# A change to a kernel

A Trainium2 kernel in Tile. Each change is traced through the code before it is run; then its result is given, and at the end why.

## The inputs

From the reference program:

~~~python
D_MODEL = 1024
BATCH = 1
SEQ = 1024
DEPTH = 2
GRID_W = 64
N_HEADS = 16
HEAD_DIM = D_MODEL // N_HEADS
NA_ROWS = 8
NA_COLS = 16
NA_QCOLS = NA_COLS
NA_KCOLS = 2 * NA_COLS
GQA_KV_HEADS = 4
GQA_GROUP = N_HEADS // GQA_KV_HEADS
Q_BLOCK = 128
ROPE_THETA = 10000.0
ROPE_PAIRS = HEAD_DIM // 4
N_GROUPS = 4
EXPERTS_PER_GROUP = 8
N_EXPERTS = N_GROUPS * EXPERTS_PER_GROUP
TOP_K = 2
D_EXPERT = D_MODEL // 2
MOE_BLOCK = 128
N_MIXERS = 2
N_NA_LAYERS = (DEPTH + 1) // 2
N_GQA_LAYERS = DEPTH // 2
DEEPNORM_ALPHA = (2 * DEPTH) ** 0.25
DEEPNORM_BETA = (8 * DEPTH) ** -0.25
ADA_INIT = 0.2
LN_EPS = 1e-5
RMS_EPS = 1e-6
DEPTH_2 = 1
CHUNK = 64
MLA_WIDTH = D_MODEL // 2
MLA_V_DIM = 64
MLA_HEADS = MLA_WIDTH // MLA_V_DIM
MLA_QK_NOPE = 64
MLA_QK_ROPE = 32
MLA_Q_RANK = D_MODEL // 4
MLA_KV_RANK = D_MODEL // 8
GDN_WIDTH = D_MODEL // 4
GDN_HEAD_DIM = 64
GDN_HEADS = GDN_WIDTH // GDN_HEAD_DIM
GDN_CONV = 4
POOL_WIDTH = D_MODEL - MLA_WIDTH - GDN_WIDTH
POOL_GROUPS = 4
def setup_inputs(seed=0):
    out = dict(first_inputs(seed))
    for name, value in second_inputs(seed + 1).items():
        if name != "x":
            out[name + "_2"] = value
    return out
def setup_inputs(seed=0):
    import zlib
    import numpy as np
    out = dict(_drawn_inputs(seed))
    spreads = {}
    factors = {'ada_b': 3.514,
     'na_rpb': 5.571,
     'gqa_q_norm': 8.0,
     'gqa_k_norm': 8.0,
     'moe_b_group': 5.332,
     'moe_b_expert': 4.68,
     'mla_q_norm_2': 8.0,
     'mla_kv_norm_2': 7.638,
     'gdn_a_log_2': 3.067,
     'gdn_out_norm_2': 19.689,
     'pool_scale_2': 10.57,
     'router_b_group_2': 28.07,
     'router_b_expert_2': 6.434}
    for name, (base, spread) in spreads.items():
        noise = np.random.default_rng([zlib.crc32(name.encode()), seed]).standard_normal(out[name].shape)
        drawn = base * np.exp(spread * noise) if base else spread * noise
        out[name] = __import__('jax').numpy.asarray(drawn.astype(out[name].dtype))
    for name, factor in factors.items():
        out[name] = (out[name] * factor).astype(out[name].dtype)
    return out
~~~

## The kernel

This version passes the check below. Parts that the changes do not touch are left out, as marked.

~~~python
import math
from contextlib import ExitStack
from itertools import chain, count, cycle, islice
import numpy as np
import concourse.bass as bass
import concourse.tile as tile
from concourse import mybir
F32 = mybir.dt.float32
F32R = mybir.dt.float32r
BF16 = mybir.dt.bfloat16
I32 = mybir.dt.int32
U32 = mybir.dt.uint32
# ... lines 13 to 17 left out
IOA = bass.IndirectOffsetOnAxis
P = 128
T = 1024
D = 1024
NT = T // P
NK = D // P
# ... lines 24 to 58 left out
    same = j[:, None] // 64 == j[None] // 64
# ... lines 60 to 79 left out
def run(*gens):
    for g in gens:
        for _ in g:
            pass
# ... lines 84 to 87 left out
    for i, _ in enumerate(main):
# ... lines 89 to 94 left out
def together(gens, n, apart):
    gens, live, wait = list(gens), [], 0
    while gens or live:
        wait -= 1
        if gens and len(live) < n and wait <= 0:
            live.append(gens.pop(0))
            wait = apart
        live = [g for g in live if next(g, live) is not live]
# ... lines 103 to 110 left out
class K:
# ... lines 112 to 116 left out
        self.es = ExitStack()
        self.groups = {}
    def pool(self, name, bufs=1, space=None, es=None, side=None):
        kw = {} if space is None else dict(space=space)
        if side:
            kw["side"] = side
        if space is None:
            kw["reuse_waits"] = "tile"
        return (es or self.es).enter_context(self.tc.tile_pool(name=name, bufs=bufs, **kw))
    def dram(self, name, shape, dt=F32):
        return self.dpool.tile(list(shape), dt, name=name)
    def psum(self, es=None):
        self.ps = self.pool("ps", space=PSUM, es=es)
# ... lines 130 to 162 left out
    def feature_major(self, src, t, scol, bcol, hh, hl, pool):
# ... lines 164 to 166 left out
        for g in range(2):
            tp = self.ps.tile([P, 4, P], F32, name="tp", bufs=2)
# ... lines 169 to 180 left out
    def condition(self, c, name):
        t = self.col(self.cp, c[0], name)
        ins = self.nc.scalar.activation(t, t, AF.Silu)
        return t, ins
    def first_rows(self, x, ca, w, b, scol, bcol, hh, hl, q, r, closed):
        nc, ps = self.nc, self.ps
        bt = self.col(q, b[0:2 * D], "bt")
        o = ps.tile([P, 16], F32, name="O", bufs=1)
# ... lines 189 to 200 left out
        def column(n):
            acc = q.tile([P, 512], F32, name="acc", bufs=2)
# ... lines 203 to 217 left out
        def parts(t, g):
            tp, y = f.pop((t, g)), r.tile([P, 4, P], F32, name="fm", bufs=6)
# ... lines 220 to 254 left out
    def modulation(self, ca, w, b, mod, first, last, pool):
# ... lines 256 to 258 left out
        tiles = []
        def load():
            if todo:
                n, k = todo.pop(0)
                s = slice(n * 512, (n + 1) * 512)
                W = pool.tile([P, 512], F32, name="mw", bufs=MWB)
# ... lines 265 to 272 left out
        def total(acc, n):
            for _ in range(LATE):
                yield
            W = taken()
# ... lines 277 to 282 left out
        late = iter(())
        for _ in range(MWB - 1):
            load()
        for n in range(first, last):
            acc = pool.tile([P, 512], F32, name="macc", bufs=2)
            for k in range(NK):
                next(late, None)
                W = taken()
# ... lines 291 to 295 left out
                if k and self.side == "vector":
                    nc.vector.scalar_tensor_tensor(acc, W, ca[:, k:k + 1], acc, op0=ALU.mult, op1=ALU.add)
                elif k:
                    nc.gpsimd.tensor_add(acc, acc, W)
                yield
            run(late)
            late = total(acc, n)
        for _ in late:
            yield
    def load_out(self, lay, moe, queue):
        R = moe.R_out
        pool = moe.raw[-1]
        for j in lay.order[len(R):len(R) + (3 if len(moe.raw) == 1 else 1)]:
            R.append(pool.tile([P, 2, D], F32, name="R"))
            moe.last = queue.dma_start(R[-1], lay.w_o[j * 256:(j + 1) * 256].rearrange("(k p) f -> p k f", p=P))
        moe.out_loaded = moe.last
    def load_first(self, moe, queue, after):
        with self.tc.issue_after(after.ins):
            for _ in range(3):
                moe.load(queue)
        return moe.last
    def mixer_out(self, lay, x, ot, x1, h2, hi, pool, first, moe, done):
        nc, ps = self.nc, self.ps
        W, parts, live = {}, {}, []
        order = lay.order
# ... lines 321 to 323 left out
        def load(t):
            o = first.tile([P, NK, P], F32, name="o", bufs=2)
# ... lines 326 to 328 left out
            parts[t] = [o] + [first.tile([P, NK, P], F32R, name=n, bufs=2) for n in ("oh", "ol")]
        X0 = first.tile([P, D], F32, name="x", bufs=2)
        weights()
        with ExitStack() if lay.l == 1 else self.tc.issue_after(moe.out_loaded.ins):
            load(0)
            ins = nc.sync.dma_start(X0, x[0:P])
        late = len(moe.R_out) < 4
        if late:
            with self.tc.issue_after(ins.ins):
                self.load_out(lay, moe, nc.sync)
            ins = moe.last
# ... lines 340 to 346 stand in the diff
        nc.vector.tensor_add(B, B, t1)
# ... lines 348 to 354 stand in the diff
        def low(t, k=slice(0, NK)):
            o, oh, ol = parts[t]
            nc.vector.tensor_sub(ol[:, k], o[:, k], oh[:, k].bitcast(F32))
        rw, rb, cols = rt[0], rt[1], rt[4]
        a, c = cols[:, 2], cols[:, 3]
        ab = pool.tile([P, NK], F32, name="rab")
        nc.vector.scalar_tensor_tensor(ab, a, 1.0, cols[:, 1], op0=ALU.add, op1=ALU.mult)
        nc.vector.tensor_add(c, c, ab)
        nc.vector.scalar_tensor_tensor(a, a, 1.0, cols[:, 0], op0=ALU.add, op1=ALU.mult)
        wide = lambda v: v.unsqueeze(2).to_broadcast([P, NK, 36])
        nc.vector.tensor_mul(rw[:, 1], rw[:, 0], wide(c))
        nc.vector.tensor_mul(rw[:, 0], rw[:, 0], wide(a))
        sums = pool.tile([P, 2, 36], F32, name="rsum")
        def router_sums():
            p = ps.tile([P, 2, 36], F32, name="O", bufs=1)
            for k in range(NK):
                nc.tensor.matmul(p, self.ones, rw[:, :, k], start=(k == 0), stop=(k == NK - 1))
            yield
            nc.vector.tensor_copy(sums[:, 0], p[:, 0])
            nc.vector.tensor_add(sums[:, 1], p[:, 1], rb)
        def rest(t, X, Y):
            s = slice(t * P, (t + 1) * P)
            end = t == NT - 1
# ... lines 378 to 384 stand in the diff
                    nc.tensor.transpose(tp[n][:, k % 4, :], z[:, k * P:(k + 1) * P], self.ident)
            for n in range(2):
                f = slice(n * 512, (n + 1) * 512)
# ... lines 388 to 390 left out
                nc.vector.scalar_tensor_tensor(z[:, f], X[:, f], lay.alpha, z[:, f], op0=ALU.mult, op1=ALU.add)
                yield
                if n and not end:
                    yield
                turned(n)
                nc.vector.bn_stats(st[:, 6 * n:6 * n + 6], z[:, f])
                if n == 0:
# ... lines 398 to 412 stand in the diff
            if t in starts:
                logits[:] = [pool.tile([P, 3, 36], F32, name="rL", bufs=2)]
            L = logits[0][:, t - groups[t][0]]
# ... lines 416 to 440 stand in the diff
        for j in order[::2]:
            for f in (high, low):
                f(0, slice(2 * j, 2 * j + 4))
        if late:
            weights()
            self.load_first(moe, nc.sync, rt[3])
        with self.tc.manual_schedule(engines=MANUAL):
            for t in range(NT):
                if t + 1 < NT:
                    load(t + 1)
                if t == 1:
                    for _ in range(4):
                        moe.load()
                X = X0 if t == 0 else first.tile([P, D], F32, name="x", bufs=2)
# ... lines 455 to 458 left out
                for i in range(8):
# ... lines 460 to 464 left out
                    if t == 0 and i == 7:
                        live.append(router_sums())
                    if i == 4:
                        live.append(rest(t, X, Y))
                    live = [g for g in live if next(g, live) is not live]
                    if t + 1 < NT and i in (4, 5):
                        (high, low)[i - 4](t + 1)
            live.reverse()
            for n in count():
                live = [g for g in live if next(g, live) is not live]
                if not live:
# ... lines 476 to 478 left out
            moe.slots, moe.firsts = self.slots(slots, moe.hold, pool)
            ins = moe.gather(0)
            flag = pool.tile([P, 2], F32, name="flag")
            with self.tc.issue_after(ins.ins):
                nc.gpsimd.memset(flag[:, 0:1], 0.0)
# ... lines 484 to 494 stand in the diff
    def columns(self, lay, prev, scol, bcol):
        nc = self.nc
        with self.tc.tile_pool(name="cols", bufs=1) as q:
            g, b = self.col(q, prev.ln2_g, "g"), self.col(q, prev.ln2_b, "b")
            sh, sc = self.col(q, lay.mod[0:D], "sh"), self.col(q, lay.mod[D:2 * D], "sc")
# ... lines 500 to 516 left out
    def na_attention(self, hh, hl, w, tables, ot, start, started, side):
        nc, ps = self.nc, self.ps
        es = ExitStack()
# ... lines 520 to 534 left out
        W, last, live = [], [], []
        with self.tc.manual_schedule(engines=MANUAL):
            for j in range(4):
                hi, lo = [qk.tile([P, 2, 512], F32R, name=n, bufs=4) for n in ("KH", "KL")]
                live.append(weights_in(0, j, hi, lo, (nc.scalar if j < 2 else nc.vector, nc.gpsimd)))
                next(live[j])
                if j == 1:
                    W.extend(next(g) for g in live)
# ... lines 543 to 550 left out
        at = self.pool("naa", es=es)
# ... lines 552 to 580 left out
        raws, WT, QKV, late = {}, {}, {}, []
# ... lines 582 to 636 left out
        VW, TAB, EXT, EX, TU, OO, OT, PJ = {}, {}, {}, {}, {}, {}, [None], [None]
# ... lines 638 to 643 left out
        def bias(h, ty):
# ... lines 645 to 653 left out
            tb = TAB[h, ty] = at.tile([P, 2, 12 * cw], F32, name=f"tab{ty}")
# ... lines 655 to 658 left out
        def scores(i):
# ... lines 660 to 665 left out
            st = at.tile([P, 8], F32, name="st", bufs=4)
            for half in range(2):
                S = ps.tile([P, 384], F32, name="S", bufs=2)
# ... lines 669 to 672 left out
                E = at.tile([P, 384], F32, name="E", bufs=6)
# ... lines 674 to 679 left out
        def scaled(i):
            n = 12 * NA_CW[i % 4]
            Es, st = EX[i]
# ... lines 683 to 685 left out
        def turn(i):
            cw = NA_CW[i % 4]
            PT = at.tile([P, 6, 2, P], F32R, name="PT", bufs=2)
            for half, E in enumerate(EX.pop(i)[0]):
                tp = ps.tile([P, 4, P], F32, name="tp", bufs=2)
# ... lines 691 to 694 left out
        def product(i):
            cw = NA_CW[i % 4]
            PT, V = TU.pop(i), VW.pop(i)
            O = ps.tile([P, 2, 2, P], F32, name="O", bufs=1)
# ... lines 699 to 705 left out
        def finish1(i):
            O = OO[i]
            U = at.tile([64, 2, P], F32, name="U", bufs=2)
            nc.scalar.activation(U, O[64:P, :, 0, :], AF.Copy)
            OO[i] = O, U
        def finish2(i):
# ... lines 712 to 715 left out
            O, U = OO.pop(i)
# ... lines 717 to 770 left out
    def row(self, pool, src, name, bufs=1):
# ... lines 772 to 779 left out
    def rsqrt(self, out, v, tmp):
# ... lines 781 to 784 left out
        nc.vector.tensor_scalar(tmp, out, out, v, op0=ALU.mult, op1=ALU.mult)
        nc.vector.tensor_scalar(tmp, tmp, -0.5, 1.5, op0=ALU.mult, op1=ALU.add)
        nc.vector.tensor_scalar_mul(out, out, tmp)
    def normal(self, out, z, s):
# ... lines 789 to 793 left out
        nc.vector.tensor_scalar(s[:, 17:18], s[:, 12:13], s[:, 15:16], -1.0, op0=ALU.mult, op1=ALU.mult)
        yield
        nc.scalar.activation(out, z, AF.Identity, bias=s[:, 17:18], scale=s[:, 15:16])
    def route_setup(self):
# ... lines 798 to 802 left out
        with self.tc.tile_pool(name="io", bufs=1, side="right") as q:
            io = q.tile([P, P], I32, name="io")
            nc.gpsimd.iota(io, pattern=[[1, P]], base=0, channel_multiplier=0)
            nc.vector.tensor_copy(self.places, io)
        self.iota = self.places[:, :32]
# ... lines 808 to 810 left out
        self.ids = cp.tile([P, NT, 2, 2], I32, name="ids")
        for k in range(2):
            nc.gpsimd.iota(self.ids[:, :, k, 0], pattern=[[P, NT]], base=0, channel_multiplier=1)
            nc.gpsimd.iota(self.ids[:, :, k, 1], pattern=[[2 * P, NT]], base=k, channel_multiplier=2)
        self.marks = cp.tile([P, NT, 2, 2], F32, name="marks")
        nc.vector.tensor_copy(self.marks, self.ids)
        nc.vector.tensor_scalar_add(self.marks, self.marks, 1.0)
        e = cp.tile([P, 4], F32, name="empty")
        nc.gpsimd.memset(e.bitcast(I32), 1 << 20)
        nc.vector.memset(e[:, 2:4], 0.0)
        self.tables = [self.dram(f"table{l}", [32 * T, 4]) for l in range(3)]
        with self.tc.tile_pool(name="tbi", bufs=1, side="right") as q:
            f = q.tile([P, 256, 4], F32, name="f")
# ... lines 824 to 830 stand in the diff
        nc.sync.dma_start(rw[:, 0, :, 0:4], wg.rearrange("(k p) e -> p k e", p=P))
        nc.sync.dma_start(rw[:, 0, :, 4:36], we.rearrange("(k p) e -> p k e", p=P))
        cols = pool.tile([P, 4, NK], F32, name="rcols")
        for j, v in enumerate((lay.ln1_g, lay.ln1_b, lay.mod[4 * D:5 * D], lay.mod[3 * D:4 * D])):
            nc.sync.dma_start(cols[:, j], v.rearrange("(k p) -> p k", p=P))
# ... lines 836 to 845 stand in the diff
        tile = lambda name, *shape, dt=F32: pool.tile([P, 3] + list(shape), dt, name=name, bufs=1)[:, :n]
# ... lines 847 to 857 stand in the diff
            nc.vector.max_index(ix[:, i, 0], v8[:, i], g8[:, i])
        nc.vector.tensor_copy(s[:, :, 2:3], ix[:, :, 0, 0:1])
# ... lines 860 to 865 stand in the diff
        nc.vector.tensor_scalar_mul(s[:, :, 3:4], v8[:, :, 0:1], -1.0)
        yield
        for i in range(n):
            nc.scalar.activation(s[:, i, 7:9], v8[:, i, 0:2], AF.Exp, bias=s[:, i, 3:4], accum_out=s[:, i, 4:5])
        nc.vector.tensor_copy(s[:, :, 5:7], ix[:, :, 1, 0:2])
        oh = tile("roh", 2, 32)
        nc.vector.tensor_tensor(oh, self.iota[:, None, None, :].to_broadcast([P, n, 2, 32]),
# ... lines 873 to 881 stand in the diff
            nc.tensor.matmul(pp[:, i + 1:], self.ones, both[:, i:i + 1].to_broadcast([P, n - 1 - i, 32]), start=False, stop=False)
        nc.tensor.matmul(pp, self.ones, acc[:, None, :].to_broadcast([P, n, 32]), start=False, stop=True)
# ... lines 884 to 893 stand in the diff
                             flat(m).unsqueeze(3).to_broadcast([P, 2 * n, 3, 32]))
        yield
# ... lines 896 to 901 stand in the diff
        for i in range(n):
            nc.vector.tensor_add(acc, acc, both[:, i])
        si = pool.tile([P, 3, 2], I32, name="rsi", bufs=2)[:, :n]
        nc.vector.scalar_tensor_tensor(s[:, :, 5:7], s[:, :, 5:7], float(T), s[:, :, 9:11], op0=ALU.mult, op1=ALU.add)
        nc.vector.tensor_copy(si, s[:, :, 5:7])
        def note():
            for i in range(n):
                for k in range(2):
                    ins = nc.gpsimd.indirect_dma_start(out=table, out_offset=IOA(ap=si[:, i, k:k + 1], axis=0),
                                                       in_=pl[:, i, k, :], in_offset=None)
                    self.apart("table", ins)
        if not end:
            note()
        else:
            self.note = note
        yield
        for i in range(n):
            for k in range(2):
                nc.tensor.matmul(slots, at[:, i, k], w[:, i, k].rearrange("p w e -> p (w e)"), start=(ts[i] == 0 and k == 0), stop=(end and k == 1))
    def slots(self, v, hold, pool):
        nc = self.nc
        t = hold.tile([P, 3, 32], F32, name="slots")
        m = pool.tile([P, 2, 32], F32, name="none")
        v = v.rearrange("p (w e) -> p w e", w=3)
        nc.vector.tensor_scalar(m, v[:, 0:2], 0.0, float(1 << 20), op0=ALU.is_equal, op1=ALU.mult)
        nc.vector.scalar_tensor_tensor(m, m, -1.0, v[:, 0:2], op0=ALU.add, op1=ALU.add)
        a = hold.tile([P, 3], I32, name="first")
        nc.vector.tensor_scalar_min(a, m[:, 0, 0:3], float(T - 1))
        nc.vector.tensor_copy(t.bitcast(I32)[:, 0:2], m)
        nc.vector.tensor_copy(t[:, 2], v[:, 2])
        return t, a
    def apart(self, key, ins):
        for o in self.groups.setdefault(key, []):
            self.tc.declare_no_dep(ins.ins, o.ins, reason="places of their own")
# ... lines 936 to 967 stand in the diff
        nc.gpsimd.indirect_dma_start(out=X, out_offset=None, in_=h2d, in_offset=IOA(ap=sl.bitcast(I32)[:, 0:1], axis=0),
                                     bounds_check=T - 1, oob_is_err=False)
    def extra(self, li, table, moe, hi):
        nc = self.nc
        n = nc.values_load(li[0:1, 33:34], min_val=0, max_val=16)
        X, sl = moe.X[2], moe.first
        sp = (mybir.EngineType.SP,)
        with self.tc.For_i(0, n, 1) as i:
            e = nc.values_load(li[0:1, bass.ds(i + 17, 1)], engines=sp, min_val=0, max_val=31)
            W = [w[bass.ds(e, 1)].rearrange("o k f -> (o k) f") for w in moe.w]
            O = self.expert(X, sl[:, 2:3], *W, moe.g2, moe.FF, cycle(moe.raw[:2]), hi, moe.wk)
            nc.gpsimd.indirect_dma_start(out=moe.y, out_offset=IOA(ap=sl.bitcast(I32)[:, 1:2], axis=0), in_=O, in_offset=None,
                                         bounds_check=2 * T - 1, oob_is_err=False)
            f = nc.values_load(li[0:1, bass.ds(i + 1, 1)], engines=sp, min_val=0, max_val=255)
            self.extra_rows(f, table, moe.h2d, X, sl)
    def expert(self, x, gate, w_gate, w_up, w_down, g2, FF, raw, hi, wk):
        nc, ps = self.nc, self.ps
        NF = FF // P
        gu, dn = [], []
        if FF == 512:
            for w in (w_gate, w_up):
                for j in range(2):
                    r = next(raw).tile([P, 4, 512], F32, name="R")
                    nc.sync.dma_start(r, w[j * 512:(j + 1) * 512].rearrange("(k p) f -> p k f", p=P))
                    gu.append(r)
        else:
            for j in range(2):
                r = next(raw).tile([P, 4, 2, 256], F32, name="R")
                for a, w in enumerate((w_gate, w_up)):
                    nc.sync.dma_start(r[:, :, a], w[j * 512:(j + 1) * 512].rearrange("(k p) f -> p k f", p=P))
                gu.append(r.rearrange("p k a f -> p k (a f)"))
        for j in range(NF // 2):
            r = next(raw).tile([P, 2, D], F32, name="R")
            nc.sync.dma_start(r, w_down[j * 256:(j + 1) * 256].rearrange("(k p) f -> p k f", p=P))
            dn.append(r)
        xh = wk.tile([P, NK, P], F32R, name="xh", bufs=2)
        xl = wk.tile([P, NK, P], F32R, name="xl", bufs=2)
        for g in range(2):
            tp = ps.tile([P, 4, P], F32, name="tp", bufs=2)
            for c in range(4):
                k = 4 * g + c
                nc.tensor.transpose(tp[:, c, :], x[:, k * P:(k + 1) * P], self.ident)
            self.evac_split(tp, xh[:, 4 * g:4 * g + 4], xl[:, 4 * g:4 * g + 4])
        acc = [ps.tile([P, 512], F32, name="pj", bufs=2) for _ in range(len(gu) // 2)]
        for j, r in enumerate(gu):
            wh, wl = self.split(r, *[hi.tile([P, 4, 512], F32R, name=n) for n in "HL"])
            o = acc[j // 2]
# ... lines 1015 to 1021 left out
        th = wk.tile([P, NF, P], F32R, name="th", bufs=2)
        tl = wk.tile([P, NF, P], F32R, name="tl", bufs=2)
        tp = ps.tile([P, 4, P], F32, name="tp", bufs=2)
# ... lines 1025 to 1035 left out
        O = wk.tile([P, D], F32, name="O", bufs=2)
# ... lines 1037 to 1046 left out
    def attend(self, blocks, at, ps, other, rate, spare=None):
# ... lines 1048 to 1052 left out
        def score_stream():
            for blk in blocks:
                ahead.append(blk)
                blk.E, blk.st = [], at.tile([P, 4, 4], F32, name="st", bufs=4)
                for a in range(4):
                    yield blk, a
        def score(blk, a):
            S = ps.tile([P, T], F32, name="S", bufs=2)
# ... lines 1061 to 1072 left out
        def turn(blk, c):
            a0 = min(a for a in range(4) if blk.nk[a] > c)
            tp = ps.tile([P, 4, P], F32, name="tp", bufs=3)
# ... lines 1076 to 1081 left out
        def product(blk, c, a0, ph, pl):
            last = max(blk.nk) - 1
            if c == 0:
                blk.O = ps.tile([P, 4, P], F32, name="O", bufs=1)
# ... lines 1086 to 1089 left out
        def finish1(blk):
            U = blk.U = at.tile([64, 4, P], F32, name="U", bufs=1)
# ... lines 1092 to 1094 left out
            r = ps.tile([P, 4, P], F32, name="tp", bufs=3)
# ... lines 1096 to 1108 left out
        for _ in range(5):
# ... lines 1110 to 1150 left out
    def gqa_in(self, rest, scol, bcol, w, q_gain, k_gain):
        nc = self.nc
        es = ExitStack()
# ... lines 1154 to 1160 left out
        ps = self.ps = self.pool("gps", space=PSUM, es=es)
        parts, live = {}, []
# ... lines 1163 to 1169 left out
        def fetch(n):
            if n < 12:
                grp, j = (2, 0, 1)[n // 4], n % 4
                raws.append(rp.tile([P, 2, 512], F32, name="raw", bufs=3))
                nc.sync.dma_start(raws[n], w[j * 256:(j + 1) * 256, grp * 512:(grp + 1) * 512].rearrange("(k p) f -> p k f", p=P))
        W = {0: [], 1: [], 2: []}
# ... lines 1176 to 1186 left out
        for nm, g in (("q", q_gain), ("k", k_gain)):
            gr = self.row(rp, g, "gr" + nm)
            A = wp.tile([P, NT, 64], F32, name="A" + nm)
            B = wp.tile([P, NT, 64], F32, name="B" + nm)
# ... lines 1191 to 1196 left out
        def post(t, grp, pj):
# ... lines 1198 to 1200 left out
            A, B = tabs[k]
# ... lines 1202 to 1245 left out
            for g in range(2):
                yield
                tp = ps.tile([P, 4, P], F32, name="tq", bufs=3)
# ... lines 1249 to 1254 left out
        with self.tc.manual_schedule(engines=MANUAL):
# ... lines 1256 to 1263 left out
            for t in range(NT):
# ... lines 1265 to 1267 left out
                for grp in (2, 0, 1):
                    pj = ps.tile([P, 512], F32, name="pj", bufs=3)
                    for half in range(2):
# ... lines 1271 to 1273 left out
                        live = [g for g in live if next(g, live) is not live]
# ... lines 1275 to 1288 left out
        es = ExitStack()
        kv = self.pool("gkv", es=es)
        at = self.pool("ga", es=es)
        mp = self.pool("mod", es=es)
        ps = self.pool("gps2", space=PSUM, es=es)
# ... lines 1294 to 1346 left out
        es = ExitStack()
# ... lines 1348 to 1355 left out
        el = ExitStack()
# ... lines 1357 to 1367 left out
    def hybrid_in(self, hh, hl, a, ot, hp, hz, wp, ps, rows, out, cols):
# ... lines 1369 to 1376 left out
        RAW, W = {}, {}
# ... lines 1378 to 1404 left out
            def step(t, n=1):
                if 0 <= t < NT:
                    run(part(made[t], n))
# ... lines 1408 to 1447 left out
        late = [self.pool_mixer(f["p"], a["pool_w_2"][0], a["pool_scale_2"][0], ot, wp, spare, ps)]
# ... lines 1449 to 1532 left out
    def delta(self, f, a, ot):
        nc = self.nc
        es = ExitStack()
        ps = self.pool("dps", space=PSUM, es=es)
        cp = self.pool("dc", es=es)
        q = self.pool("dq", es=es)
        incl, after, one = [cp.tile([P, P], F32, name=n) for n in ("incl", "after", "one")]
# ... lines 1540 to 1552 left out
        B = cp.tile([P, NT, 4], F32, name="B")
# ... lines 1554 to 1593 left out
        def tile_terms(t):
# ... lines 1595 to 1634 left out
            E = mine([P, 4, P], "e")
# ... lines 1636 to 1651 left out
            X = mine([P, 4, 64], "x")
# ... lines 1653 to 1683 left out
            U = mine([P, 4, 2, 64], "e")
# ... lines 1685 to 1699 left out
            end = mine([P, 4, 4, 64], "tm")
# ... lines 1701 to 1736 left out
            O = mine([P, 4, 64], "x")
# ... lines 1738 to 1761 left out
    def latent_load(self, a, es):
# ... lines 1763 to 1768 left out
        with self.tc.tile_pool(name="mlr", bufs=1) as r:
            W = r.tile([P, 2, 8, 64], F32, name="wkv")
# ... lines 1771 to 1774 left out
    def latent(self, f, a, ot, early, spare, side, last_head):
        nc = self.nc
        es = ExitStack()
        mp = self.pool("ml", es=es)
        e1 = ExitStack()
        ps = self.pool("mps", space=PSUM, es=e1)
# ... lines 1781 to 1802 left out
        ps = self.pool("mps2", space=PSUM, es=es)
        self.spare, self.side = (ps, "tp", 3), "pool"
        at = self.pool("ma", es=es)
        wuq = a["mla_w_uq_2"][0].rearrange("(k p) (h f) -> p k h f", p=P, f=96)
        WQ, QS, last, sides = {}, {}, [], {}
        def fetch(h):
            if h > 7:
                return
            W = WQ[h] = at.tile([P, 2, P], F32, name="wq", bufs=2)
# ... lines 1812 to 1814 left out
        def queries(h):
# ... lines 1816 to 1821 left out
            late = []
            for c in range(2):
                s = slice(c * 512, (c + 1) * 512)
                b = ps.tile([P, 512], F32, name="tp", bufs=3)
# ... lines 1826 to 1835 left out
                late = []
# ... lines 1837 to 1843 left out
                b = ps.tile([P, 512], F32, name="tp", bufs=3)
# ... lines 1845 to 1852 left out
        def blocks():
            OT = None
            for h in range(8):
                if h == 7:
                    last_head()
                if h % 2 == 0:
                    OT = at.tile([P, T], F32, name="OT", bufs=2)
# ... lines 1860 to 1887 left out
        run(keys(0), queries(0), queries(1))
        with self.tc.manual_schedule(engines=MANUAL):
            self.attend(blocks(), at, ps, self.behind(last[0], side), 0.3, spare)
        es.close()
class Experts:
    AHEAD = 3
    def __init__(self, k, h2d, y, w_gate, w_up, w_down):
# ... lines 1895 to 1901 left out
        for e in range(32 + lag):
            if e < 32:
                self.seq += [("g", e, j) for j in range(self.FF // 128)]
            if e >= lag:
# ... lines 1906 to 1912 stand in the diff
        if i == self.n or place == len(self.raw):
            return
        self.loaded += 1
# ... lines 1916 to 1921 left out
            r = raw.tile([P, 2, D], F32, name="R")
            start(r, down[e, j * 256:(j + 1) * 256].rearrange("(k p) f -> p k f", p=P))
        elif self.FF == 512:
            r = raw.tile([P, 4, 512], F32, name="R")
            start(r, (gate, up)[j // 2][e, j % 2 * 512:j % 2 * 512 + 512].rearrange("(k p) f -> p k f", p=P))
        else:
            r = raw.tile([P, 4, 2, 256], F32, name="R")
# ... lines 1929 to 1931 left out
        self.R[i] = r
    def more(self, pool, px):
        self.X = [px.tile([P, D], F32, name=f"X{j}") for j in range(3)]
        self.raw.append(pool)
# ... lines 1936 to 1942 left out
        self.R[i] = r, hi, lo = [self.R[i]] + [self.hi.tile(list(self.R[i].shape), F32R, name=n) for n in "HL"]
# ... lines 1944 to 1956 left out
    def gather(self, e):
        if e < 32:
            i = self.firsts[:, e:e + 1] if e < 3 else self.slots.bitcast(I32)[:, 0, e:e + 1]
# ... lines 1960 to 1964 left out
    def turned(self, src, g, n, dst):
        k = self.k
        tp = k.ps.tile([P, 4, P], F32, name="tp", bufs=2)
# ... lines 1968 to 1985 left out
    def hidden(self, e):
        self.th[e] = [self.wk.tile([P, self.NF, P], F32R, name=n, bufs=2) for n in ("th", "tl")]
        self.turned(self.a.pop(e), 0, self.NF, self.th[e])
    def done(self, e):
        nc = self.nc
        O = self.wk.tile([P, D], F32, name="O", bufs=2)
# ... lines 1992 to 1994 left out
        ins = nc.gpsimd.indirect_dma_start(out=self.y, out_offset=IOA(ap=self.slots.bitcast(I32)[:, 1, e:e + 1], axis=0), in_=O,
                                           in_offset=None, bounds_check=2 * T - 1, oob_is_err=False)
        self.k.apart("y", ins)
    def wide(self, kind, e, j):
        if kind == "g":
            if j == 0:
                self.acc[e] = [self.k.ps.tile([P, 512], F32, name=n, bufs=2) for n in ("pj", "S")]
# ... lines 2002 to 2021 left out
    def narrow(self, kind, e, j):
        if kind == "g":
            if j == 0:
                self.acc[e] = [self.k.ps.tile([P, 512], F32, name="pj", bufs=2)]
# ... lines 2026 to 2044 left out
    def step(self, i):
        kind, e, j = self.seq[i]
        k = self.k
        (self.wide if self.FF == 512 else self.narrow)(kind, e, j)
        if self.made < i + 4:
            self.make()
        wh, wl = self.W.pop(i)
        if kind == "g":
            xh, xl = self.x[e]
            for c in range(4):
                q = 4 * (j % 2) + c
                k.mm3(self.acc[e][j // 2], xh[:, q], xl[:, q], wh[:, c], wl[:, c], q == 0, q == NK - 1)
        else:
            th, tl = self.th[e]
            for c in range(2):
                q = 2 * j + c
# ... lines 2061 to 2069 stand in the diff
                self.tokens(0, g)
# ... lines 2071 to 2078 stand in the diff
        self.y = y.rearrange("(t k) f -> t k f", k=2)
        self.pool, self.n, self.z = pool, n, {}
        for t in range(n):
            self.load(t, pool, n)
        self.gains = [k.row(pool, v, "g", 2) for v in (lay.ln2_g, lay.ln2_b)]
    def load(self, t, pool, n):
        self.z[t] = pool.tile([P, D], F32, name="z", bufs=n)
        self.k.nc.sync.dma_start(self.z[t], self.x1[t * P:(t + 1) * P])
    def combined(self, t, out, pool, use=None, mul=None, add=None, queue=None, deep=2):
# ... lines 2088 to 2100 left out
        nc.vector.scalar_tensor_tensor(z, z, self.lay.alpha, Y[:, 0], op0=ALU.mult, op1=ALU.add)
        yield
        st = pool.tile([P, 20], F32, name="lnst", bufs=4)
        for j in range(2):
            nc.vector.bn_stats(st[:, 6 * j:6 * j + 6], z[:, j * 512:(j + 1) * 512])
        yield from k.normal(z, z, st)
# ... lines 2107 to 2110 left out
        (add or nc.gpsimd).tensor_add(z, z, b)
        (queue or nc.gpsimd).dma_start(out[s], z)
    def combine(self, out, pool):
        nc = self.k.nc
        late = lambda t: nc.vector if t > NT - 4 else nc.gpsimd
        tiles = [self.combined(t, out, pool, None, late(t), late(t), nc.sync, NT) for t in range(NT)]
        for g in tiles:
            next(g)
        run(*tiles)
# ... lines 2120 to 2122 left out
def build(tc, i, cst, out, stop=3):
    k = K(tc, i, cst)
    nc = tc.nc
    with k.es:
# ... lines 2127 to 2134 left out
        moe = ("w_group", "b_group", "w_expert", "b_expert")
        L = [Layer(alpha=4.0 ** 0.25, mod=mods[l], w_o=w, l=l,
# ... lines 2137 to 2140 left out
        L.append(Layer(alpha=2.0 ** 0.25, mod=mods[2], w_o=i["w_out_2"][0], l=2,
                       ln1_g=i["ln1_g_2"][0], ln1_b=i["ln1_b_2"][0], ln2_g=i["ln2_g_2"][0], ln2_b=i["ln2_b_2"][0],
                       router=[i[f"router_{n}_2"][0] for n in moe],
                       experts=[i[f"moe_w_{n}_2"][0] for n in ("gate", "up", "down")],
                       order=(2, 3, 0, 1)))
        x = [i["x"][0], k.dram("x_1", [T, D]), k.dram("x_2", [T, D]), out]
        ot = k.dram("ot", [D, T])
        x1 = k.dram("x1", [T, D])
# ... lines 2149 to 2152 left out
        for l, lay in enumerate(L[:stop]):
# ... lines 2154 to 2156 left out
            def ahead(queue):
                eh.close()
                moe.raw.append(k.pool(f"raw{len(moe.raw)}", bufs=RING[:7].count(len(moe.raw)), es=er, side="right"))
                if queue:
                    k.load_out(lay, moe, queue)
                if len(moe.R_out) == 4:
                    return k.load_first(moe, queue, moe.last)
            with ExitStack() as es:
                if l != 1:
                    hp = k.pool("hT", es=eh, side="right")
                    hh = hp.tile([P, NK, T], F32R, name="hh")
                    hl = hp.tile([P, NK, T], F32R, name="hl")
                if l == 0:
                    mp = k.pool("mod", es=es)
                    ew, ex = ExitStack(), ExitStack()
                    start = k.first_rows(x[0], c1, i["ada_w"][0], i["ada_b"][0], *cols[0], hh, hl,
                                         k.pool("xw", es=ew), k.pool("xl", es=ex, side="right"), ew.close)
                    with tc.manual_schedule(engines=MANUAL):
                        next(start)
                    k.na_attention(hh, hl, i["na_w_qkv"][0], k.na_tables, ot, start, ex.close,
                                   chain(k.modulation(c1, i["ada_w"][0], i["ada_b"][0], mods[0], 4, 12, mp),
                                         k.modulation(c1, i["ada_w"][1], i["ada_b"][1], mods[1], 0, 4, mp)))
                elif l == 1:
                    e0.close()
                    qkv = k.gqa_in(lambda t, use, q: rows.combined(t, x[1], q, use), *cols[1],
                                   i["gqa_w_qkv"][0], i["gqa_q_norm"][0], i["gqa_k_norm"][0])
                    ep.close()
# ... lines 2184 to 2186 left out
                    e0 = ExitStack()
                    k.psum(e0)
                else:
                    e0.close()
                    k.hybrid(hh, hl, i, ot, rows, x[l], cols[l], eh.close, ep.close,
                             lambda q: k.modulation(c2, i["w_mod_2"][0], i["b_mod_2"][0], mods[2], 9, 12, q), ahead)
                    e0 = ExitStack()
                    k.psum(e0)
            ep = ExitStack()
            with er, ExitStack() as es:
                while len(moe.raw) < 2:
                    ahead(None if l == 2 else nc.sync)
                kp = k.pool("keep", es=ep)
                hi = moe.hi = k.pool("hi", bufs=4, es=es, side="right")
                moe.hold = kp
                with ExitStack() as em:
                    with ExitStack() as eq, ExitStack() as ef:
                        q = k.pool("mo", es=eq, side="right")
                        first = k.pool("mof", es=ef)
                        def done():
# ... lines 2207 to 2220 stand in the diff
            rows.combine(out, q)
        ep.close()
        e0.close()
_OUT = (1, T, D)
# ... lines 2225 to 2239 left out
~~~

## The check

Each version is built for the chip and then run in the instruction-level simulator with its race detector on. The run must end, and the outputs must be finite and agree with the reference within bounds. A version can fail by a data race, a semaphore race, a deadlock, NaN or inf, wrong values, a read of memory that it has not written, or a refusal by the build. The simulator fills memory that was never written with NaN and refuses most reads of bytes that still belong to an earlier tile. Tile gives a tile its slot at its first write; tiles of one tag take their slots in the order in which the code first writes them, while other ready work may be reordered; a deadlock over slots is found when the kernel is built. The race detector takes semaphore waits and drains, with what follows from them, as order. Queue order serves between TensorE's matmuls and transposes, except in the row-tile case below; on another engine it does not order a compute instruction's write after an earlier compute instruction's read, whatever the distance. It also counts as data races, when nothing orders them, two engines on one PSUM bank and 32-partition quadrant, reads included; two matmuls from different row tiles of one tiling mode into one bank and quadrant; and two Pool instructions in which different Q7 cores both read or both write the same 16 partitions, the cores being counted from each operand's start partition. A wait on an engine's compute instruction covers its earlier compute instructions. Most reads of SBUF or PSUM bytes last written under another tensor's name are refused, padding included.

## Change 1, to the kernel above

~~~diff
--- before.py
+++ after.py
@@ -340,7 +340,7 @@
         with self.tc.issue_after(ins.ins):
             G1, A, B = [self.row(q, lay.mod[j * D:(j + 1) * D], f"mod{j}") for q, j in ((first, 2), (pool, 4), (pool, 3))]
             g, b = self.row(pool, lay.ln1_g, "lng"), self.row(pool, lay.ln1_b, "lnb")
-            rt = self.router_load(pool, lay)
+            rt = self.router_load(pool, lay, moe.hold)
         nc.vector.tensor_scalar_add(G1, G1, 1.0)
         t1 = pool.tile([P, D], F32, name="z", bufs=2)
         nc.vector.scalar_tensor_tensor(t1, A, 1.0, b, op0=ALU.add, op1=ALU.mult)
@@ -348,7 +348,7 @@
         nc.vector.scalar_tensor_tensor(A, A, 1.0, g, op0=ALU.add, op1=ALU.mult)
         slots = ps.tile([P, 96], F32, name="R", bufs=1)
         finish, logits = [], []
-        groups = {t: g for g in ((0, 1, 2), (3, 4, 5), (6,), (7,)) for t in g}
+        groups = {t: g for g in ((0, 1, 2), (3, 4, 5), (6, 7)) for t in g}
         starts = {g[0] for g in groups.values()}
         def high(t, k=slice(0, NK)):
             nc.scalar.activation(parts[t][1][:, k], parts[t][0][:, k], AF.Copy)
@@ -378,7 +378,12 @@
             z = pool.tile([P, D], F32, name="z", bufs=2)
             st = pool.tile([P, 20], F32, name="lnst", bufs=4)
             hT = pool.tile([P, NK, P], F32, name="h2T", bufs=1)
-            tp = [None, None]
+            tp, lp = [None, None], []
+            def logit(ks):
+                if 0 in ks:
+                    lp[:] = [ps.tile([P, 36], F32, name="O", bufs=1)]
+                for k in ks:
+                    nc.tensor.matmul(lp[0], hT[:, k, :], rw[:, 0, k], start=(k == 0), stop=(k == NK - 1))
             def turned(n):
                 tp[n] = ps.tile([P, 4, P], F32, name="tp", bufs=2)
                 for k in range(4 * n, 4 * n + 4):
@@ -398,15 +403,15 @@
                     yield
                     nc.scalar.activation(hT[:, 0:4], tp[0], AF.Copy)
                     yield
+                    if end:
+                        logit(range(4))
             norm = self.normal(z, z, st)
             next(norm)
             yield
             nc.scalar.activation(hT[:, 4:8], tp[1], AF.Copy)
             next(norm)
             yield
-            lp = ps.tile([P, 36], F32, name="O", bufs=1)
-            for k in range(NK):
-                nc.tensor.matmul(lp, hT[:, k, :], rw[:, 0, k], start=(k == 0), stop=(k == NK - 1))
+            logit(range(4, 8) if end else range(8))
             next(norm)
             tb = pool.tile([P, 36], F32, name="rtb", bufs=2)
             nc.vector.scalar_tensor_tensor(tb, sums[:, 0], st[:, 17:18], sums[:, 1], op0=ALU.mult, op1=ALU.add)
@@ -416,25 +421,25 @@
             yield
             run(norm)
             h = pool.tile([P, D], F32, name="h", bufs=1)
+            late = t > NT - 3
             def modulated():
                 nc.vector.tensor_mul(h, z, A)
-                (nc.vector if end else nc.gpsimd).tensor_add(h, h, B)
+                yield
+                (nc.vector if late else nc.gpsimd).tensor_add(h, h, B)
                 (nc.sync if end else nc.gpsimd).dma_start(h2[s], h)
-            if end:
-                modulated()
-            nc.vector.scalar_tensor_tensor(L, lp, st[:, 15:16], tb, op0=ALU.mult, op1=ALU.add)
-            if t == groups[t][-1]:
-                live.append(self.route(groups[t], logits[0], rt, self.tables[lay.l], pool, slots))
-            yield
-            if not end:
-                modulated()
-            yield
             def last():
                 nc.vector.tensor_mul(z, z, g)
                 yield
-                self.rows_done = (nc.vector if t > NT - 3 else nc.gpsimd).tensor_add(z, z, b)
-                (nc.sync if end else nc.gpsimd).dma_start(x1[s], z)
-            if end:
+                (nc.vector if late else nc.gpsimd).tensor_add(z, z, b)
+                (nc.sync if late else nc.gpsimd).dma_start(x1[s], z)
+            nc.vector.scalar_tensor_tensor(L, lp[0], st[:, 15:16], tb, op0=ALU.mult, op1=ALU.add)
+            if t == groups[t][-1]:
+                live.append(self.route(groups[t], logits[0], rt, self.tables[lay.l], pool, slots, modulated() if end else iter(())))
+            yield
+            if not end:
+                run(modulated())
+            yield
+            if late:
                 finish.append(last())
             else:
                 run(last())
@@ -484,11 +489,10 @@
             for e in range(1, 3):
                 ins = moe.gather(e)
             nc.vector.tensor_copy(flag[:, 1:2], flag[:, 0:1])
-            next(finish[0])
             for _ in range(2):
                 moe.high()
             moe.low()
-            run(finish[0])
+            run(*finish)
             with self.tc.issue_after(ins.ins):
                 self.note()
         return rt[2]
@@ -824,7 +828,7 @@
             nc.vector.tensor_copy(f.bitcast(I32), e.bitcast(I32)[:, None, :].to_broadcast([P, 256, 4]))
             for tb in self.tables:
                 nc.gpsimd.dma_start(tb.rearrange("(p s) w -> p s w", p=P), f)
-    def router_load(self, pool, lay):
+    def router_load(self, pool, lay, hold):
         nc = self.nc
         wg, bg, we, be = lay.router
         rw = pool.tile([P, 2, NK, 36], F32, name="rw")
@@ -836,10 +840,10 @@
         rb = pool.tile([P, 36], F32, name="rb")
         for o, n, b in ((0, 4, bg), (4, 32, be)):
             last = nc.sync.dma_start(rb[:, o:o + n], bass.AP(tensor=b.tensor, offset=b.offset, ap=[[0, P], [1, n]]))
-        acc = pool.tile([P, 32], F32, name="acc")
+        acc = hold.tile([P, 32], F32, name="acc")
         nc.vector.memset(acc, 0.0)
         return rw, rb, acc, last, cols
-    def route(self, ts, L, rt, table, pool, slots):
+    def route(self, ts, L, rt, table, pool, slots, aside):
         nc, ps = self.nc, self.ps
         acc, n, end = rt[2], len(ts), ts[-1] == NT - 1
         L, ids, marks = L[:, :n], self.ids[:, ts[0]:ts[0] + n], self.marks[:, ts[0]:ts[0] + n]
@@ -847,11 +851,13 @@
         wide = lambda v, *shape: v.to_broadcast([P, n] + list(shape))
         g8, v8, ix = tile("rg8", 8), tile("rv8", 8), tile("rix", 2, 8, dt=U32)
         s = tile("rs", 12)
+        step = lambda k=1: () if end else range(k)
         nc.vector.memset(g8, -1.0)
         nc.vector.tensor_reduce(s[:, :, 0], L[:, :, 0:4], axis=AX.X, op=ALU.max, negate=True)
         yield
         for i in range(n):
             nc.scalar.activation(g8[:, i, 0:4], L[:, i, 0:4], AF.Exp, bias=s[:, i, 0:1], accum_out=s[:, i, 1:2])
+        next(aside, None)
         yield
         for i in range(n):
             nc.vector.max(v8[:, i], g8[:, i])
@@ -860,6 +866,8 @@
         lm = tile("rlm", 32)
         nc.vector.tensor_tensor(lm, wide(self.egrp.rearrange("p g e -> p (g e)")[:, None, :], 32), wide(s[:, :, 2:3], 32), op=ALU.not_equal)
         nc.vector.scalar_tensor_tensor(lm, lm, NEG, L[:, :, 4:36], op0=ALU.mult, op1=ALU.add)
+        for _ in step():
+            yield
         for i in range(n):
             nc.vector.max(v8[:, i], lm[:, i])
             nc.vector.max_index(ix[:, i, 1], v8[:, i], lm[:, i])
@@ -873,9 +881,9 @@
                                 s[:, :, 5:7].unsqueeze(3).to_broadcast([P, n, 2, 32]), op=ALU.is_equal)
         both = tile("rbo", 32)
         nc.vector.tensor_add(both, oh[:, :, 0], oh[:, :, 1])
-        m = tile("rm", 2, 3)
-        nc.vector.tensor_copy(m[:, :, :, 0:2], marks)
-        yield
+        next(aside, None)
+        for _ in step(2):
+            yield
         pp = ps.tile([P, 3, 36], F32, name="O", bufs=1)[:, :n, :32]
         nc.tensor.matmul(pp, self.ltri, both, start=True, stop=False)
         for i in range(n - 1):
@@ -884,10 +892,14 @@
         nc.vector.tensor_mul(s[:, :, 4:5], s[:, :, 4:5], s[:, :, 1:2])
         nc.vector.reciprocal(s[:, :, 11:12], s[:, :, 4:5])
         pl = pool.tile([P, 3, 2, 4], F32, name="rpl", bufs=2)[:, :n]
+        m = tile("rm", 2, 3)
+        nc.vector.tensor_copy(m[:, :, :, 0:2], marks)
         nc.vector.memset(pl[:, :, :, 3], 0.0)
         nc.vector.tensor_copy(pl.bitcast(I32)[:, :, :, 0:2], ids)
         nc.vector.tensor_tensor(pl[:, :, :, 2], s[:, :, 7:9], wide(s[:, :, 11:12], 2), op=ALU.mult)
         nc.vector.tensor_copy(m[:, :, :, 2], pl[:, :, :, 2])
+        for _ in step():
+            yield
         w = tile("rw3", 2, 3, 32)
         flat = lambda v: v.rearrange("p t k w -> p (t k) w")
         nc.vector.tensor_mul(w.rearrange("p t k w e -> p (t k) w e"), flat(oh).unsqueeze(2).to_broadcast([P, 2 * n, 3, 32]),
@@ -896,6 +908,8 @@
         hit = tile("rhit", 2, 32)
         nc.vector.tensor_mul(hit, oh, pp.unsqueeze(2).to_broadcast([P, n, 2, 32]))
         nc.vector.tensor_reduce(s[:, :, 9:11], hit, axis=AX.X, op=ALU.add)
+        for _ in step():
+            yield
         at = tile("rat", 2, P)
         nc.vector.tensor_tensor(at, self.places[:, None, None, :].to_broadcast([P, n, 2, P]),
                                 s[:, :, 9:11].unsqueeze(3).to_broadcast([P, n, 2, P]), op=ALU.is_equal)
@@ -936,32 +950,38 @@
         self.groups[key].append(ins)
     def extra_list(self, acc, hold, pool):
         nc = self.nc
-        io = pool.tile([1, 32, 8], I32, name="eio")
+        io = [pool.tile([1, 32, 8], I32, name="eio") for _ in range(2)]
         idx = pool.tile([1, 32, 8], F32, name="eix")
         thr = pool.tile([1, 32, 8], F32, name="eth")
-        nc.gpsimd.iota(io, pattern=[[8, 32], [1, 8]], base=0, channel_multiplier=0)
-        nc.vector.tensor_copy(idx, io)
-        nc.gpsimd.iota(io, pattern=[[0, 32], [P, 8]], base=0, channel_multiplier=0)
-        nc.vector.tensor_copy(thr, io)
-        nc.vector.memset(thr[:, :, 0], 1.0e9)
+        nc.gpsimd.iota(io[0], pattern=[[8, 32], [1, 8]], base=0, channel_multiplier=0)
+        nc.gpsimd.iota(io[1], pattern=[[0, 32], [P, 8]], base=0, channel_multiplier=0)
         c = self.ps.tile([1, 32], F32, name="tp", bufs=2)
         nc.tensor.matmul(c, self.ones[:, 0:1], acc, start=True, stop=True)
+        nc.vector.tensor_copy(idx, io[0])
+        nc.vector.tensor_copy(thr, io[1])
+        nc.vector.memset(thr[:, :, 0], 1.0e9)
         k = thr
         nc.vector.tensor_tensor(k, c.unsqueeze(2).to_broadcast([1, 32, 8]), thr, op=ALU.is_gt)
+        yield
         kf = k.rearrange("p e b -> p (e b)")
         n = pool.tile([1, 1], F32, name="en")
         nc.vector.tensor_reduce(n, kf, axis=AX.X, op=ALU.add)
+        yield
         nc.vector.tensor_mul(k, k, idx)
+        yield
         v = pool.tile([1, 16], F32, name="ev")
         nc.vector.max(v[:, 0:8], kf)
+        yield
         nc.vector.match_replace(kf, v[:, 0:8], kf, 0.0)
+        yield
         nc.vector.max(v[:, 8:16], kf)
+        yield
         li = hold.tile([1, 34], I32, name="el")
         nc.vector.memset(li[:, 16:17], 0)
         nc.vector.tensor_copy(li[:, 0:16], v)
         nc.vector.tensor_single_scalar(li[:, 17:33], li[:, 0:16], 3, op=ALU.arith_shift_right)
         nc.vector.tensor_copy(li[:, 33:34], n)
-        return li
+        yield li
     def extra_rows(self, f, table, h2d, X, sl):
         nc = self.nc
         nc.sync.dma_start(sl, table.rearrange("(f s) w -> f s w", s=P)[bass.ds(f, 1)].rearrange("o s w -> (o s) w"))
@@ -1906,7 +1926,7 @@
                 self.seq += [("d", e - lag, j) for j in range(self.NF // 2)]
         self.n = len(self.seq)
         self.loaded, self.made, self.lows, self.R, self.W = 0, 0, 0, {}, {}
-        self.x, self.th, self.a, self.acc, self.out = {}, {}, {}, {}, {}
+        self.x, self.th, self.a, self.acc, self.out, self.li = {}, {}, {}, {}, {}, None
     def load(self, queue=None):
         i = self.loaded
         place = RING[i % len(RING)]
@@ -2061,9 +2081,11 @@
                 for n in range(2):
                     s = slice(n * 512, (n + 1) * 512)
                     k.mm3(self.out[e][n], th[:, q], tl[:, q], wh[:, c, s], wl[:, c, s], q == 0, q == self.NF - 1)
-    def run(self, g2, wk, li, table):
+    def run(self, g2, wk, counts, table):
         nc, k = self.nc, self.k
-        self.wk, self.g2, self.li, self.table = wk, g2, li, table
+        self.wk, self.g2, self.table = wk, g2, table
+        es = ExitStack()
+        extra = k.extra_list(counts, self.hold, k.pool("el", es=es))
         self.first = wk.tile([P, 4], F32, name="xsl")
         with k.tc.manual_schedule(engines=MANUAL):
             for g in range(2):
@@ -2071,8 +2093,12 @@
             self.low()
             self.make()
             for i in range(self.n):
+                if i > 7:
+                    self.li = next(extra, None) or self.li
                 self.step(i)
             self.done(31)
+        es.close()
+        return self.li
 class Rows:
     def __init__(self, k, lay, x1, y, pool, n):
         self.k, self.lay, self.x1 = k, lay, x1
@@ -2207,14 +2233,12 @@
                             ef.close()
                             moe.more(k.pool("more", bufs=RING.count(2), es=em), k.pool("X", es=em))
                         acc = k.mixer_out(lay, x[l], ot, x1, h2, hi, q, first, moe, done)
-                        with tc.issue_after(k.rows_done.ins):
-                            li = k.extra_list(acc, kp, q)
                     wk = k.pool("wk", es=es, side="right")
                     g2 = k.row(wk, lay.mod[5 * D:], "g2")
                     nc.vector.tensor_scalar_add(g2, g2, 1.0)
                     if l + 1 < stop:
                         k.columns(L[l + 1], lay, *cols[l + 1])
-                    moe.run(g2, wk, li, k.tables[l])
+                    li = moe.run(g2, wk, acc, k.tables[l])
                 k.extra(li, k.tables[l], moe, hi)
                 rows = Rows(k, lay, x1, y, k.pool("pre", es=ep), PRE[l])
         with tc.tile_pool(name="comb", bufs=1) as q:
~~~

### Trace

1. Hunks in order.
 - `router_load` receives `moe.hold`, and `acc` moves into it.
 - Groups (6,) and (7,) become (6, 7).
 - `logit` writes `lp[0]` (PSUM tag "O", bufs=1), in two halves for t = 7.
 - `modulated` gains a yield, and for the last tile it is driven from `route` as `aside`. `last()` is deferred for t = 6 and 7.
 - `finish` is run whole after the gathers.
 - `route` gains `step()` yields for every group but the last, and `m` moves after `pl`.
 - `extra_list` becomes a generator with two "eio" tiles. It is driven from `Experts.run` in a new pool "el", and `li` is returned from there.

2. `acc` in `hold`. It is written by `nc.vector.memset(acc, 0.0)` under the same name and updated by `tensor_add(acc, acc, both[:, i])`. `moe.hold = kp` is set before `mixer_out`. The other printed `hold` names are "slots", "first" and "el", so no slot is shared. It outlives pool "mo", as the late matmul in `extra_list` needs. Closed.

3. Group (6, 7). n = 2 fits the `[P, 3]` tiles, and `ids[:, 6:8]` is in range of NT = 8. `logits` is renewed at t = 6 because 6 is in `starts`. "rL" has two slots, and group (3, 4, 5) still owns one. In `slots`, `start` is true only for `ts[i] == 0 and k == 0`, and stop at `end and k == 1` closes the last group's matmuls. Closed for `ids` and "rL".

4. Split `logit` for t = 7. The first half reads `hT[:, 0:4]` after the activation that writes it, and the second half reads `hT[:, 4:8]` after its own activation. start is at k = 0 and stop at k = 7. The Trainium skill's PSUM page says that a `first_mm` matmul clears the written bits of its bank. Between the halves only another "O" tile could share that bank, and with one slot none can be live. Closed for values.

5. Who holds the single "O" slot, and when? Its users here are `router_sums`, `lp` of each row tile, and `pp` of each `route`. Question: can the longer `route` hold `pp` across the next `lp`?
 Every line of `route` from its first yield to `hit` is printed, so its calls for a group other than the last can be counted.
 - Call 1: `g8` memset and reduce, yield.
 - Call 2: exp, yield.
 - Call 3: max, `lm`, new yield.
 - Call 4: second max, scale by -1, yield.
 - Call 5: exp, `oh`, `both`, then `step(2)`, the first yield.
 - Call 6: the second of those yields, no work.
 - Call 7: `pp` matmuls, `pl`, `m`, new yield.
 - Call 8: `w`, yield.
 - Call 9: `nc.vector.tensor_mul(hit, oh, pp...)`, the only read of `pp`.
 Before the change, `pp` was in call 5 and `hit` in call 6.

6. Place this against `rest`. `live.append(self.route(...))` happens inside the pass in which `rest(5)` reads `lp[0]` into L. The comprehension iterates that same list, so `route` makes call 1 in that pass, called r. `pp` is therefore written in pass r+6 and read in pass r+8.
 `rest(6)` is appended exactly eight passes after `rest(5)` (`for i in range(8)`, at `i == 4`). Both are non-final tiles with the same yields, so any yield in the omitted lines 388 to 390 shifts both equally. Hence `rest(6)` writes its `lp` one call before its L, in pass r+7, and reads it in pass r+8.

7. Order inside pass r+8. Which comes first, L of tile 6 or `hit`? From the printed yields, L is in call 9 of `rest`: with `rest(5)` starting at t = 5, i = 4, that is t = 6, i = 4 or later. `rest(6)` is appended at t = 6, i = 4 ahead of that pass, so it stands in the list before `route`, which is appended during the pass. The order stays so through the later passes. With no hidden yield the sequence is:
 - t = 7, i = 2: `pp` matmuls take slot "O".
 - t = 7, i = 3: `lp(6)` matmuls need slot "O", held by `pp`.
 - t = 7, i = 4: `scalar_tensor_tensor(L, lp[0], ...)` on VectorE, then `hit` reading `pp` on VectorE.
 Group (0, 1, 2) does the same earlier, with `pp` at t = 4, i = 2, `lp(3)` at i = 3, and L of tile 3 before `hit` at i = 4.

8. Does that close into a cycle? `lp(3)` may be written only after `pp` is released, and the release needs `hit`. `hit` stands behind L of tile 3 in the VectorE program. L needs the `lp(3)` matmuls. The three wait on each other for ever if VectorE keeps code order. The Trainium skill's PSUM page calls VectorE's queue strict FIFO, so an issued L cannot be overtaken. The code sits in `manual_schedule(engines=MANUAL)`; the definition of MANUAL is left out. Only a MANUAL without VectorE would let the scheduler move `hit` forward. Before the change `hit` fell in pass r+5, ahead of `lp` in pass r+7, and no such cycle existed.

9. The last group. By the drain the earlier route is gone, and `lp(7)` is read by L before `route` for (6, 7) writes `pp`. `step` returns nothing there. Both `next(aside, None)` calls run `modulated` to its end, so `h2` is stored before `gather(0)`. The "z" slots of tiles 6 and 7 are the two available, and `run(*finish)` reads them later with no third tile. Closed.

10. `extra_list`. Pool "el" has bufs=1, so both "eio" tiles share one slot. `io[1]`'s iota must wait for the copy of `io[0]` into `idx`. That copy follows in code but is on VectorE and needs only the first iota; GpSimd waits while VectorE goes on, so no cycle arises. `c` takes a "tp" slot and is read in the same call. `li` is finished around trip 14 of 192 or more. "el" is opened last and closed first. It adds about 4 KiB after "mo" and "mof" are closed; the total cannot be formed. The omitted users of `self.li` cannot be checked.

11. Weighing. No value fault or unwritten read appears in the printed lines. The finding is the single "O" slot: `pp` now spans the next tile's `lp`, whose reader precedes `pp`'s reader on VectorE. It is met first at tile 3, on every input, and slot cycles are found at the build. The one reservation is the unseen MANUAL. The forecast is a deadlock over the "O" slot.

Verdict before the run: it deadlocks (chance of passing: 10 in 100).

### Result

The version deadlocked.

~~~text
DeadlockException: Deadlock detected!
Tile eio_6827 (needed by I-6831, InstIota from kernel.py::957) is waiting for a slot of tag 'eio' (without tag= or offset=, a tile's tag is its name) of pool 'el' (bufs=1); all of that tag's slots are held by eio_6826.
Tile R_6548 (needed by I-6549, InstDMACopy from kernel.py::1939) is waiting for a slot of tag 'R' (without tag= or offset=, a tile's tag is its name) of pool 'raw1' (bufs=4); all of that tag's slots are held by R_5324, R_5326, R_5328, R_5496.
Tile R_6632 (needed by I-6633, InstDMACopy from kernel.py::1939) is waiting for a slot of tag 'R' (without tag= or offset=, a tile's tag is its name) of pool 'raw0' (bufs=3); all of that tag's slots are held by R_5490, R_5492, R_5494.
Tile o_6122 (needed by I-6123, InstDMACopy from kernel.py::328) is waiting for a slot of tag 'o' (without tag= or offset=, a tile's tag is its name) of pool 'mof' (bufs=2); all of that tag's slots are held by o_5839, o_6014.
Tile x_6127 (needed by I-6128, InstDMACopy from kernel.py::461) is waiting for a slot of tag 'x' (without tag= or offset=, a tile's tag is its name) of pool 'mof' (bufs=2); all of that tag's slots are held by x_5844, x_6019.
Tile O_5920 (needed by I-5921, InstMatmult from kernel.py::386) is waiting for a slot of tag 'O' (without tag= or offset=, a tile's tag is its name) of pool 'ps' (bufs=1); all of that tag's slots are held by O_5900.
If the tiles on a line above must be live at the same time, raise bufs= for their tag or give some of them another tag.
  line 2260, in kernel: with tile.TileContext(nc) as tc:
~~~

## Why change 1 failed

Another version passed the same check. Against the failing version:

~~~diff
--- before.py
+++ after.py
@@ -898,8 +898,6 @@
         nc.vector.tensor_copy(pl.bitcast(I32)[:, :, :, 0:2], ids)
         nc.vector.tensor_tensor(pl[:, :, :, 2], s[:, :, 7:9], wide(s[:, :, 11:12], 2), op=ALU.mult)
         nc.vector.tensor_copy(m[:, :, :, 2], pl[:, :, :, 2])
-        for _ in step():
-            yield
         w = tile("rw3", 2, 3, 32)
         flat = lambda v: v.rearrange("p t k w -> p (t k) w")
         nc.vector.tensor_mul(w.rearrange("p t k w e -> p (t k) w e"), flat(oh).unsqueeze(2).to_broadcast([P, 2 * n, 3, 32]),
@@ -913,6 +911,8 @@
         at = tile("rat", 2, P)
         nc.vector.tensor_tensor(at, self.places[:, None, None, :].to_broadcast([P, n, 2, P]),
                                 s[:, :, 9:11].unsqueeze(3).to_broadcast([P, n, 2, P]), op=ALU.is_equal)
+        for _ in step():
+            yield
         for i in range(n):
             nc.vector.tensor_add(acc, acc, both[:, i])
         si = pool.tile([P, 3, 2], I32, name="rsi", bufs=2)[:, :n]
@@ -931,7 +931,7 @@
         yield
         for i in range(n):
             for k in range(2):
-                nc.tensor.matmul(slots, at[:, i, k], w[:, i, k].rearrange("p w e -> p (w e)"), start=(ts[i] == 0 and k == 0), stop=(end and k == 1))
+                nc.tensor.matmul(slots, at[:, i, k], w[:, i, k].rearrange("p w e -> p (w e)"), start=(ts[i] == 0 and k == 0), stop=(ts[i] == NT - 1 and k == 1))
     def slots(self, v, hold, pool):
         nc = self.nc
         t = hold.tile([P, 3, 32], F32, name="slots")
~~~

The rule comes from the code and the message: tag "O" of pool `ps` has one slot, and tiles of one tag are first written in code order. `O_5920`, needed by a matmul that is the line in `logit`, waits for `O_5900`. The holder's line is not named; likely it is `pp` of `route`.

Counted from the pass r in which `route` makes its first call, the added `step()` yields put the `pp` matmuls in pass r+6 and `nc.vector.tensor_mul(hit, oh, pp...` in pass r+8. The next group's first tile writes `lp[0]` in pass r+7. It reads it in `scalar_tensor_tensor(L, lp[0], ...)` in pass r+8. `rest` stands before `route` in `live`, so on VectorE that read precedes `hit`. `lp` needs `pp` released, the release needs `hit`, and `hit` waits behind the read of `lp`. The first case is tile 3.

The repair drops the yield before `w = tile("rw3", ...)`. `hit` then falls in pass r+7, before the read of `lp` in r+8, so the cycle is gone: a cure. The dropped yield returns after `at`, beyond the last read of `pp`. The other changed line only alters when `stop` is set on the `slots` matmuls; it moves no access to tag "O". The `eio`, `R`, `o` and `x` lines are likely waits behind the same standstill, and the `eio` pair stays in the passing version.

On a chip. The build stops while the instructions are being ordered, so no program exists and nothing reaches a chip.

The trace in hindsight. The forecast was right, by the right cause. Steps 5 to 8 decided it: calls 7 and 9, passes r+6, r+7 and r+8 recount correctly.

Step 3, "stop at `end and k == 1` closes the last group's matmuls": with group (6, 7), `end` holds for both tiles, so stop is set at tile 6 and again at tile 7.

Step 10, "about 4 KiB": with one `eio` slot, three 1,024-byte tiles plus `en` and `ev` make 3,140 bytes before padding. "192 or more": that is the `FF == 512` count; the narrow branch, at 256, gives 96.

Step 7 assumed no hidden yield and step 8 left `MANUAL` open; the deadlock settles that the cycle stands. Step 10's `eio` wait closes no cycle of its own: the passing version keeps that pair.

To carry over. When yields are added to a generator that holds a one-slot tile, count in passes its first write and last read against the next tile of that tag; where the engine keeps code order, the last read must precede the next tile's reader on the same engine.
